# A change to a kernel

A Trainium2 kernel in raw Bass. Each change is traced through the code before it is run; then its result is given, and at the end why.

## The inputs

From the reference program:

~~~python
D_MODEL = 1024
BATCH = 1
SEQ = 256
DEPTH = 2
D_MIX = D_MODEL
POOL_WIDTH = D_MIX // 4
POOL_WINDOWS = (2, 4, 8, 16)
POOL_GROUP_DIM = POOL_WIDTH // len(POOL_WINDOWS)
NSA_WIDTH = D_MIX - POOL_WIDTH
N_Q_HEADS = 8
HEAD_DIM = NSA_WIDTH // N_Q_HEADS
N_KV_GROUPS = 2
HEADS_PER_GROUP = N_Q_HEADS // N_KV_GROUPS
KV_WIDTH = N_KV_GROUPS * HEAD_DIM
N_BRANCHES = 3
CMP_STRIDE = 16
CMP_BLOCK = 2 * CMP_STRIDE
SLC_BLOCK = 64
N_SELECT = 16
WINDOW = 512
Q_BLOCK = 128
D_FF = 2816
D_IN = POOL_WIDTH + NSA_WIDTH + 6 * KV_WIDTH + N_BRANCHES * N_Q_HEADS
ALPHA = (2.0 * DEPTH) ** 0.25
BETA = (8.0 * DEPTH) ** -0.25
LN_EPS = 1e-5
NEG_BIG = -1e30
SEL_BIG = 1e30
GRID_W = 64
CTX_LEN = 256
HEAD_DIM_2 = 64
A_Q_HEADS = 8
A_KV_HEADS = 2
B_HEADS = 4
B_KEY_DIM = 128
B_VAL_DIM = 128
HGRN_CHUNK = 32
C_HEADS = 16
NA_ROWS = 8
NA_COLS = 16
CONV_W = 3
ROPE_THETA = 10000.0
EPS = 1e-6
ATTN_SCALE = HEAD_DIM_2 ** -0.5
HGRN_SCALE = B_KEY_DIM ** -0.5
N_EVEN = (DEPTH + 1) // 2
def setup_inputs(seed=0):
    out = dict(first_inputs(seed))
    for name, value in second_inputs(seed + 1).items():
        if name != "x":
            out[name + "_2"] = value
    return out
def setup_inputs(seed=0):
    import zlib
    import numpy as np
    out = dict(_drawn_inputs(seed))
    spreads = {}
    factors = {'pool_scale': 8.0,
     'cmp_pos_k': 57.01,
     'cmp_pos_v': 8.0,
     'even_q_norm_2': 6.966,
     'even_k_norm_2': 8.0,
     'odd_rpb_2': 8.0,
     'ffn_conv_b_2': 4.206}
    for name, (base, spread) in spreads.items():
        noise = np.random.default_rng([zlib.crc32(name.encode()), seed]).standard_normal(out[name].shape)
        drawn = base * np.exp(spread * noise) if base else spread * noise
        out[name] = jnp.asarray(drawn.astype(out[name].dtype))
    for name, factor in factors.items():
        out[name] = (out[name] * factor).astype(out[name].dtype)
    return out
~~~

## The kernel

This version passes the check below. Parts that the changes do not touch are left out, as marked.

~~~python
from contextlib import ExitStack, contextmanager
import numpy as np
import concourse.bass as bass
from concourse import mybir
class Buffers:
    pass
class Conv:
    def __init__(self, tap, bias):
        self.tap, self.bias = tap, bias
F32 = mybir.dt.float32
F32R = mybir.dt.float32r
ALU = mybir.AluOpType
ACT = mybir.ActivationFunctionType
AX = mybir.AxisListType
ds = bass.ds
P = 128
D = 1024
FT = D // P
S = 256
# ... lines 20 to 23 left out
NF = D_FF // P
# ... lines 25 to 35 left out
KVW = NG * HD
# ... lines 37 to 72 left out
def shape_constants():
# ... lines 74 to 85 left out
    for g, w in enumerate(POOL_WINDOWS):
# ... lines 87 to 99 left out
    for n, h in enumerate(LEVELS):
# ... lines 101 to 105 left out
        if 2 * h <= SUB:
            for d, pairs in enumerate((same & (u % (2 * h) < h) & late, same & (u % (2 * h) >= h) & ~late)):
# ... lines 108 to 161 left out
def params_phase(nc, k, w, ahead):
    names = ["ahead_in", "zeroed", "c_zeroed", "rows_in", "consts_in", "turned", "x_in", "x_turned", "x_used", "par_ready"]
    with ExitStack() as ctx:
# ... lines 165 to 173 left out
        with phase(nc, names) as (block, s):
# ... lines 175 to 208 left out
            def _(act):
# ... lines 210 to 219 left out
                for n, name in enumerate(("c", "c_ctx")):
                    act.activation(k.c_pad[:, :, n], k.par[:, PAR[name]:PAR[name] + FT], ACT.Silu)
# ... lines 222 to 246 left out
def ln_scalar(act, k, s, t, par_g, par_b):
    for tt in range(TT):
# ... lines 249 to 251 left out
        act.activation(t.z[:, tt, BANK:D], k.ps[:, 2 * tt + 1, :], ACT.Identity, bias=t.shift[:, tt:tt + 1],
                       scale=t.rstd[:, tt:tt + 1]).then_inc(s["z1_ready"], 1)
    for f in (0, 1, 4, 5):
        act.wait_ge(s["ln_turned"], f // 2 + 1)
        act.activation(k.x_T[:, f, 0:S], turned(k, f), ACT.Identity, bias=par_b(f), scale=par_g(f))
# ... lines 257 to 266 left out
def ln_buffers(nc, ctx):
    def sb(name, shape):
        return ctx.enter_context(nc.sbuf_tensor(f"{name}_{nc.next_id()}", shape, F32))
# ... lines 270 to 300 left out
        dve.scalar_tensor_tensor(k.x_T[:, f, cols:cols + S], turned(k, f, bank), gain(f), k.x_T[:, f, cols:cols + S],
                                 ALU.mult, ALU.add)
def post_vector(dve, k, s, t, gain, cols, st=0, bank=4):
    post_scale(dve, k, s, t, st)
    post_add(dve, k, s, gain, cols, st, bank)
def first_tiles(nc, ctx):
    got = Buffers()
    got.gu = [ctx.enter_context(nc.sbuf_tensor(f"w_gu{n}_{nc.next_id()}", [P, 2, FT, P], F32)) for n in range(2)]
    got.dn = [ctx.enter_context(nc.sbuf_tensor(f"w_dn{n}_{nc.next_id()}", [P, D], F32)) for n in range(2)]
    return got
def first_loads(tiles, w_gate, w_up, w_down):
    got = []
    for n in range(2):
# ... lines 314 to 320 stand in the diff
    PAIRS = (NF - 8) // 2
# ... lines 322 to 334 stand in the diff
        h_lo = [sb(f"h_lo{n}", [P, S], F32R) for n in range(2)]
        cv = [sb(f"conv{n}", [P, 2, S]) for n in range(2)] if conv else None
        wm = sb("w_mod", [P, 2, MODG, MODW]) if mod else None
        cst = sb("mod_c", [P, MODROWS]) if mod else None
        mod_rows = sb("mod_rows", [P, 2, MODW]) if mod else None
# ... lines 340 to 347 stand in the diff
                if mod:
                    turn(0, True)
                with eng.Fori(0, PAIRS) as j:
                    for n in range(2):
                        step(j * 2 + (4 + n), n, None)
                    if mod:
                        turn(j + 1, False)
                for t in range(NF - 4, NF):
                    step(t, t % 2, t)
            @block.sync
            def _(sp):
                def load_gu(i, n):
# ... lines 360 to 370 left out
                with sp.Fori(0, NF // 2 - 1) as j:
                    for n in range(2):
                        sp.wait_ge(s["gu_split"], j * 2 + n + 1)
                        load_gu(j * 2 + (n + 2), n)
                        sp.wait_ge(s["dn_split"], j * 2 + n + 1)
                        load_dn(j * 2 + (n + 2), n)
                if reloads:
                    sp.wait_ge(s["gu_split"], NF)
                    sp.wait_ge(s["dn_split"], NF)
                load_ahead(sp, s, ahead)
            @block.tensor
            def _(pe):
# ... lines 383 to 393 stand in the diff
                            if p == 0:
                                pe.wait_ge(s["w_hi"], a + 1)
                            if p == 1:
                                pe.wait_ge(s["gate0_split"] if a == 0 else s["gu_split"], 1)
# ... lines 398 to 406 stand in the diff
                    for tt in range(TT):
                        for c in range(2):
                            for p, (h, wt) in enumerate(((h_hi, dn_hi), (h_hi, dn_lo), (h_lo, dn_hi))):
                                last = pe.matmul(k.ps[:, 2 * tt + c, :], h[n][:, tt * P:(tt + 1) * P], wt[n][:, c * BANK:(c + 1) * BANK],
                                                 start=(first and p == 0), stop=(end and p == 2), skip_group_check=True)
                        if end:
                            last.then_inc(s["tile_done"], 1)
                    if not end:
                        last.then_inc(s["down_done"], 1)
                def mod_turn(f, first):
                    pe.wait_ge(s["c_staged"], f + 1)
                    for half in range(2):
                        pe.wait_ge(s[f"wm{half}_in"], f * 16 + 16)
                        for j in range(MODG):
                            last = pe.matmul(k.ps[j * MODROWS:(j + 1) * MODROWS, 6 + half, 0:MODW], cst[:, :], wm[:, half, j, :],
                                             start=first, stop=False, skip_group_check=True)
                        last.then_inc(s["mod_done"], 1)
                def mod_to_columns():
                    pe.wait_ge(s["mod_kept"], 2)
                    for half in range(2):
                        for i in range(MODT):
# ... lines 428 to 435 stand in the diff
                        gate_up(t, n)
                    if mod and fixed == NF - 3:
                        mod_to_columns()
                    if fixed is None or fixed >= 1:
                        down(t - 1, 1 - n, first=(fixed == 1 and not ln))
                if ln:
                    for tt in range(TT):
                        for f in range(FT):
                            pe.matmul(k.ps[:, 2 * tt + f // 4, f % 4 * P:(f % 4 + 1) * P], k.x_T[:, f, tt * P:(tt + 1) * P],
                                      k.alpha[:, :], start=(f % 4 == 0), stop=False, skip_group_check=True)
                tiles(pe, step, mod_turn)
                down(LAST, LAST % 2, end=True)
                turn_tensor(pe, k, s, t_ln.z, s["ln_turned"] if ln else s["po_turned"])
            @block.scalar
            def _(act):
                def hi_gu(t, n, a, fixed):
                    if a == 0:
                        act.wait_ge(gu_in[n], 16 * (fixed - n) + 32 if fixed is not None else (t - n) * 16 + 32)
                    act.activation(gu_hi[n][:, a, :, :], wgu[n][:, a, :, :], ACT.Copy).then_inc(s["w_hi"], 1)
                def hi_dn(t, n, fixed):
                    act.wait_ge(dn_in[n], 8 * (fixed - n) + 16 if fixed is not None else (t - n) * 8 + 16)
                    act.activation(dn_hi[n][:, :], wdn[n][:, :], ACT.Copy).then_inc(s["w_hi"], 1)
# ... lines 458 to 469 stand in the diff
                            act.wait_ge(s["mod_done"], t - (3 - half))
                            load_mod((t - 2) // 2, half)
                    if mod and fixed == NF - 4:
                        act.wait_ge(s["mod_done"], 2 * FT)
                        for half in range(2):
                            act.activation(mod_rows[:, half, :], k.ps[:, 6 + half, 0:MODW], ACT.Copy).then_inc(s["mod_kept"], 1)
                    if more_gu:
                        hi_gu(t + 2, n, 0, None if fixed is None else fixed + 2)
                    if conv is not None:
# ... lines 479 to 484 stand in the diff
                    if more_dn:
                        act.wait_ge(s["down_done"], t)
                        hi_dn(t + 1, 1 - n, None if fixed is None else fixed + 1)
                def load_mod(f, half):
                    act.dma_start(wm[:, half, :, :].rearrange("p j n -> p (j n)"), mod[0](f, half)).then_inc(s[f"wm{half}_in"], 16)
                if mod:
                    for half in range(2):
                        load_mod(0, half)
                for n in range(2):
                    hi_gu(n, n, 0, n)
                    hi_gu(n, n, 1, n)
                for n in range(2):
# ... lines 497 to 503 left out
            def _(pool):
                for f in range(FT):
                    pool.wait_ge(s["x_hi"], f + 1)
                    pool.tensor_tensor(x_lo[:, f, :], src(f), x_hi[:, f, :].bitcast(F32), ALU.subtract).then_inc(s["x_lo"], 1)
# ... lines 508 to 512 left out
            @block.vector
            def _(dve):
                def lo_gu(n, a, made, first=False):
                    dve.wait_ge(s["w_hi"], made)
                    last = dve.tensor_tensor(gu_lo[n][:, a, :, :], wgu[n][:, a, :, :], gu_hi[n][:, a, :, :].bitcast(F32), ALU.subtract)
                    if a == 1:
                        last.then_inc(s["gu_split"], 1)
                    if first:
                        last.then_inc(s["gate0_split"], 1)
                def lo_dn(n, made):
                    dve.wait_ge(s["w_hi"], made)
                    dve.tensor_tensor(dn_lo[n][:, :], wdn[n][:, :], dn_hi[n][:, :].bitcast(F32), ALU.subtract).then_inc(s["dn_split"], 1)
                def step(t, n, fixed):
# ... lines 526 to 543 stand in the diff
                        dve.wait_ge(s["act_done"], t + 1)
                        dve.tensor_tensor(hid[n][:, :], sil[n][:, :], cv[n][:, 0, :], ALU.mult).then_inc(s["h_full"], 1)
                    if more_gu:
                        lo_gu(n, 1, made + 2)
                    dve.wait_ge(s["h_hi"], t + 1)
                    dve.tensor_tensor(h_lo[n][:, :], hid[n][:, :], h_hi[n][:, :].bitcast(F32), ALU.subtract).then_inc(s["h_ready"], 1)
                    if more_dn:
                        lo_dn(1 - n, made + (3 if more_gu else 1))
                    if mod and fixed == NF - 2:
                        dve.wait_ge(s["mod_turned"], 1)
                        for half in range(2):
                            dve.tensor_tensor(mod[1](half), k.ps[:, 6 + half, 0:MODW].rearrange("p (i j s) -> p j i s", i=MODT, j=MODG)[:, :, :, 0:2],
                                              mod[2](half), ALU.add)
                for f in range(FT):
                    dve.tensor_copy(x_hi[:, f, :], src(f)).then_inc(s["x_hi"], 1)
# ... lines 559 to 568 left out
def ffn_both_phase(nc, k, b, w_gate, w_up, w_down, conv, gains, loaded, ahead):
    names = ["gu0_in", "gu1_in", "dn0_in", "dn1_in", "x_hi", "x_lo_early", "x_lo_late", "w_hi", "gate0_split", "gu_split", "dn_split", "gu_done",
             "mid_ready", "mid_step", "act_done", "h_full", "h_hi", "h_ready", "down_done", "pair0_in", "pair1_in", "pair_hi", "pair_lo", "pair_done",
# ... lines 572 to 576 left out
    T = S + CTX
    with ExitStack() as ctx:
        def sb(name, shape, dt=F32):
            return ctx.enter_context(nc.sbuf_tensor(f"{name}_{nc.next_id()}", shape, dt))
        x_hi = nc.alloc_sbuf_tensor_at(f"both_x_hi_{nc.next_id()}", [P, FT, T], F32R, offset=b.y_at)
        x_lo = nc.alloc_sbuf_tensor_at(f"both_x_lo_{nc.next_id()}", [P, FT, T], F32R, offset=b.h_at)
        ctx_hid = b.bias[:, :, :, :].rearrange("p h j c -> p (h j c)")[:, 0:NF * CTX].rearrange("p (i t) -> p i t", t=CTX)
        wgu, wdn = loaded.gu, loaded.dn
        gu_hi = [sb(f"gu_hi{n}", [P, 2, FT, P], F32R) for n in range(2)]
        gu_lo = [sb(f"gu_lo{n}", [P, 2, FT, P], F32R) for n in range(2)]
        dn_hi = [sb(f"dn_hi{n}", [P, D], F32R) for n in range(2)]
        dn_lo = [sb(f"dn_lo{n}", [P, D], F32R) for n in range(2)]
        sil = [sb(f"silu{n}", [P, T]) for n in range(2)]
        hid = [sb(f"hid{n}", [P, S]) for n in range(2)]
# ... lines 591 to 594 left out
        cv = [sb(f"conv{n}", [P, 2, 2, S]) for n in range(2)]
        t_ln = ln_buffers(nc, ctx)
        with phase(nc, names) as (block, s):
            gu_in, dn_in, pair_in = ([s[f"{x}0_in"], s[f"{x}1_in"]] for x in ("gu", "dn", "pair"))
            def gu(n, a):
                return k.ps[:, 4 + 2 * n + a, :]
            def streams(n, a):
                return gu(n, a).rearrange("p (s t) -> p s t", s=2)
# ... lines 603 to 613 left out
            def _(sp):
# ... lines 615 to 617 left out
                with sp.Fori(0, NF // 2 - 1) as j:
                    for n in range(2):
                        i = j * 2 + (n + 2)
                        sp.wait_ge(s["gu_split"], j * 2 + n + 1)
                        sp.dma_start(wgu[n][:, 0, :, :], w_gate[i]).then_inc(gu_in[n], 16)
                        sp.dma_start(wgu[n][:, 1, :, :], w_up[i]).then_inc(gu_in[n], 16)
                        sp.wait_ge(s["dn_split"], j * 2 + n + 1)
                        sp.dma_start(wdn[n][:, :], w_down[i]).then_inc(dn_in[n], 16)
                for i in range(NF // 2):
                    if i < 2:
                        sp.wait_ge(s["gu_split"], NF - 1 + i)
# ... lines 629 to 631 left out
                sp.wait_ge(s["gu_done"], NF)
                load_ahead(sp, s, ahead)
            @block.tensor
            def _(pe):
                def gate_up(t, n):
                    pe.wait_ge(s["gu_split"], t + 1)
                    for a in range(2):
                        for f in range(FT):
                            for p, (wt, x) in enumerate(((gu_hi, x_hi), (gu_hi, x_lo), (gu_lo, x_hi))):
                                last = pe.matmul(gu(n, a), wt[n][:, a, f, :], x[:, f, :], start=(f == 0 and p == 0), stop=(f == FT - 1 and p == 2))
                    last.then_inc(s["gu_done"], 1)
                def first_gate_up():
                    for p, (wt, x) in enumerate(((gu_hi, x_hi), (gu_lo, x_hi), (gu_hi, x_lo))):
                        for a in range(2):
                            if p == 0:
                                pe.wait_ge(s["w_hi"], a + 1)
                            if p == 1:
                                pe.wait_ge(s["gate0_split"] if a == 0 else s["gu_split"], 1)
                            for f in range(FT):
                                if a == 0 and p == 0:
                                    pe.wait_ge(s["x_hi"], f + 1)
                                if a == 0 and p == 2:
                                    pe.wait_ge(s["x_lo_early"] if f < HF else s["x_lo_late"], f % HF + 1)
                                last = pe.matmul(gu(0, a), wt[0][:, a, f, :], x[:, f, :], start=(f == 0 and p == 0),
                                                 stop=(f == FT - 1 and p == 2), skip_group_check=True)
                    last.then_inc(s["gu_done"], 1)
                def down(t, n, first=False, end=False):
                    pe.wait_ge(s["dn_split"], t + 1)
                    pe.wait_ge(s["h_ready"], t + 1)
                    for tt in range(TT):
                        for c in range(2):
                            for p, (h, wt) in enumerate(((h_hi, dn_hi), (h_hi, dn_lo), (h_lo, dn_hi))):
                                last = pe.matmul(k.ps[:, 2 * tt + c, :], h[n][:, tt * P:(tt + 1) * P], wt[n][:, c * BANK:(c + 1) * BANK],
                                                 start=(first and p == 0), stop=(end and p == 2), skip_group_check=True)
# ... lines 666 to 669 left out
                def step(t, n, fixed):
                    if fixed is None or fixed >= 2:
                        pe.wait_ge(s["h_full"], t - 1)
# ... lines 673 to 676 left out
                    if fixed is None or fixed >= 1:
                        down(t - 1, 1 - n, first=(fixed == 1))
                def down_pair(i):
                    n, end = i % 2, i == NF // 2 - 1
                    pe.wait_ge(s["pair_lo"], i + 1)
                    for tt in range(TT):
                        for a in range(2):
                            for c in range(2):
                                for p, (h, wt) in enumerate(((ch_hi, gu_hi), (ch_hi, gu_lo), (ch_lo, gu_hi))):
                                    last = pe.matmul(k.ps[:, 4 + 2 * tt + c, :], h[n][:, a, tt * P:(tt + 1) * P],
                                                     pair(wt, n)[:, a, c * BANK:(c + 1) * BANK], start=(i == 0 and a == 0 and p == 0),
                                                     stop=(end and a == 1 and p == 2), skip_group_check=True)
# ... lines 689 to 694 left out
                pe.wait_ge(s["h_full"], NF)
# ... lines 696 to 703 left out
            def _(act):
                def hi_gu(t, n, a, fixed):
                    if a == 0:
                        act.wait_ge(gu_in[n], 16 * (fixed - n) + 32 if fixed is not None else (t - n) * 16 + 32)
                    act.activation(gu_hi[n][:, a, :, :], wgu[n][:, a, :, :], ACT.Copy).then_inc(s["w_hi"], 1)
                def hi_dn(t, n, fixed):
                    act.wait_ge(dn_in[n], 8 * (fixed - n) + 16 if fixed is not None else (t - n) * 8 + 16)
                    act.activation(dn_hi[n][:, :], wdn[n][:, :], ACT.Copy).then_inc(s["w_hi"], 1)
                def hi_pair(i):
# ... lines 713 to 716 left out
                    for a in range(2):
                        act.activation(pair(gu_hi, n)[:, a, :], pair(wgu, n)[:, a, :], ACT.Copy).then_inc(s["pair_hi"], 1)
                    act.activation(ch_hi[n][:, :, :], ctx_hid[:, 2 * i:2 * i + 2, :], ACT.Copy).then_inc(s["pair_hi"], 1)
                def step(t, n, fixed):
                    more_gu = fixed is None or fixed + 2 <= LAST
                    more_dn = fixed is None or 1 <= fixed < LAST
                    act.wait_ge(s["gu_done"], t + 1)
                    for a in range(2):
                        act.activation(cv[n][:, a, :, :].rearrange("p s t -> p (s t)"), gu(n, a), ACT.Identity, bias=conv.bias(t, a),
                                       scale=conv.tap(1, t, a)).then_inc(s["mid_ready"], 1)
                    if more_gu:
                        hi_gu(t + 2, n, 0, None if fixed is None else fixed + 2)
                    act.wait_ge(s["mid_step"], t * 4 + 4)
                    act.activation(sil[n][:, :], cv[n][:, 1, :, :].rearrange("p s t -> p (s t)"), ACT.Silu).then_inc(s["act_done"], 1)
                    if more_gu:
                        hi_gu(t + 2, n, 1, None if fixed is None else fixed + 2)
                    act.wait_ge(s["h_full"], t + 1)
                    act.activation(h_hi[n][:, :], hid[n][:, :], ACT.Copy).then_inc(s["h_hi"], 1)
                    if more_dn:
                        act.wait_ge(s["down_done"], t)
                        hi_dn(t + 1, 1 - n, None if fixed is None else fixed + 1)
                    if fixed is not None and fixed >= NF - 2:
# ... lines 739 to 750 left out
            def _(pool):
                for f in range(HF):
                    pool.wait_ge(s["x_hi"], f + 1)
                    pool.tensor_tensor(x_lo[:, f, :], b.h_T[:, f, :], x_hi[:, f, :].bitcast(F32), ALU.subtract).then_inc(s["x_lo_early"], 1)
            @block.vector
            def _(dve):
                def lo_gu(n, a, made, first=False):
                    dve.wait_ge(s["w_hi"], made)
                    last = dve.tensor_tensor(gu_lo[n][:, a, :, :], wgu[n][:, a, :, :], gu_hi[n][:, a, :, :].bitcast(F32), ALU.subtract)
                    if a == 1:
                        last.then_inc(s["gu_split"], 1)
                    if first:
                        last.then_inc(s["gate0_split"], 1)
                def lo_dn(n, made):
                    dve.wait_ge(s["w_hi"], made)
                    dve.tensor_tensor(dn_lo[n][:, :], wdn[n][:, :], dn_hi[n][:, :].bitcast(F32), ALU.subtract).then_inc(s["dn_split"], 1)
                def lo_pair(i):
                    n = i % 2
                    for a in range(2):
                        dve.wait_ge(s["pair_hi"], 3 * i + a + 1)
                        dve.tensor_tensor(pair(gu_lo, n)[:, a, :], pair(wgu, n)[:, a, :], pair(gu_hi, n)[:, a, :].bitcast(F32), ALU.subtract)
# ... lines 772 to 774 left out
                def step(t, n, fixed):
                    more_gu = fixed is None or fixed + 2 <= LAST
                    more_dn = fixed is None or 1 <= fixed < LAST
                    made = 6 if fixed == 0 else t * 3 + 5
                    dve.wait_ge(s["mid_ready"], t * 2 + 2)
                    for a in range(2):
                        dve.scalar_tensor_tensor(cv[n][:, a, :, 1:S], streams(n, a)[:, :, 0:S - 1], conv.tap(0, t, a),
                                                 cv[n][:, a, :, 1:S], ALU.mult, ALU.add).then_inc(s["mid_step"], 1)
                    for a in range(2):
                        dve.wait_ge(s["mid_step"], t * 4 + (a + 1))
                        dve.scalar_tensor_tensor(cv[n][:, a, :, 0:S - 1], streams(n, a)[:, :, 1:S], conv.tap(2, t, a),
                                                 cv[n][:, a, :, 0:S - 1], ALU.mult, ALU.add).then_inc(s["mid_step"], 1)
                    if more_gu:
                        lo_gu(n, 0, made + 1)
                    dve.wait_ge(s["act_done"], t + 1)
                    dve.tensor_tensor(ctx_hid[:, t:t + 1, :] if fixed is not None else ctx_hid[:, ds(t, 1), :], sil[n][:, S:T].unsqueeze(1),
                                      cv[n][:, 0, 1:2, :], ALU.mult)
                    dve.tensor_tensor(hid[n][:, :], sil[n][:, 0:S], cv[n][:, 0, 0, :], ALU.mult).then_inc(s["h_full"], 1)
# ... lines 793 to 795 left out
                    dve.tensor_tensor(h_lo[n][:, :], hid[n][:, :], h_hi[n][:, :].bitcast(F32), ALU.subtract).then_inc(s["h_ready"], 1)
                    if more_dn:
                        lo_dn(1 - n, made + (3 if more_gu else 1))
                    if fixed is not None and fixed >= NF - 2:
                        lo_pair(fixed - (NF - 2))
                for f in range(FT):
                    dve.tensor_copy(x_hi[:, f, :], b.h_T[:, f, :]).then_inc(s["x_hi"], 1)
                for a in range(2):
                    lo_gu(0, a, a + 1, first=(a == 0))
                for f in range(HF, FT):
                    dve.wait_ge(s["x_hi"], f + 1)
                    dve.tensor_tensor(x_lo[:, f, :], b.h_T[:, f, :], x_hi[:, f, :].bitcast(F32), ALU.subtract).then_inc(s["x_lo_late"], 1)
# ... lines 808 to 818 left out
def out_phase(nc, k, chunks, ln=None, post=None, ahead=(), stream=None, raw=None):
    names = ["w0_in", "w1_in", "w2_in", "hi_made", "lo_made", "chunk_done", "ahead_in"] + (LN_SEMS if ln else POST_SEMS)
    LAST = len(chunks) - 1
    SLOTS = 3
    with ExitStack() as ctx:
        def sb(name, shape):
            return ctx.enter_context(nc.sbuf_tensor(f"{name}_{nc.next_id()}", shape, F32R))
        w_hi, w_lo = sb("out_w_hi", [P, SLOTS, D]), sb("out_w_lo", [P, SLOTS, D])
        y_hi, y_lo = sb("out_y_hi", [P, SLOTS, S]), sb("out_y_lo", [P, SLOTS, S])
        t = ln_buffers(nc, ctx)
        if stream is not None:
            chunks = [(y, raw[:, n % SLOTS, :]) for n, y in enumerate(chunks)]
        with phase(nc, names) as (block, s):
            @block.sync
            def _(sp):
                if stream is not None:
# ... lines 835 to 841 left out
            def _(pe):
                if ln:
                    for tt in range(TT):
                        for f in range(FT):
                            pe.matmul(k.ps[:, 2 * tt + f // 4, f % 4 * P:(f % 4 + 1) * P], k.x_T[:, f, tt * P:(tt + 1) * P],
                                      k.alpha[:, :], start=(f % 4 == 0), stop=False, skip_group_check=True)
                for n, (y, _) in enumerate(chunks):
                    rows, m = y.shape[0], n % SLOTS
                    pe.wait_ge(s["lo_made"], n + 1)
                    for tt in range(TT):
                        for c in range(2):
                            for p, (a, b) in enumerate(((y_hi, w_hi), (y_hi, w_lo), (y_lo, w_hi))):
                                last = pe.matmul(k.ps[:, 2 * tt + c, :], a[0:rows, m, tt * P:(tt + 1) * P], b[0:rows, m, c * BANK:(c + 1) * BANK],
                                                 start=(n == 0 and p == 0 and not ln), stop=(n == LAST and p == 2), skip_group_check=True)
# ... lines 856 to 861 left out
            def _(act):
                for n, (y, moving) in enumerate(chunks):
# ... lines 864 to 867 left out
                    if stream is not None:
                        act.wait_ge(s[f"w{m}_in"], n // SLOTS * 16 + 16)
                    act.activation(w_hi[0:rows, m, :], moving, ACT.Copy).then_inc(s["hi_made"], 1)
# ... lines 871 to 875 left out
            def _(dve):
                for n, (y, moving) in enumerate(chunks):
# ... lines 878 to 880 left out
                    dve.tensor_tensor(w_lo[0:rows, m, :], moving, w_hi[0:rows, m, :].bitcast(F32), ALU.subtract).then_inc(s["lo_made"], 1)
# ... lines 882 to 892 left out
def mixer1_project(nc, k, m, w, l):
# ... lines 894 to 896 left out
    with ExitStack() as ctx:
        def sb(name, shape, dt=F32):
            return ctx.enter_context(nc.sbuf_tensor(f"{name}_{nc.next_id()}", shape, dt))
        w_q = sb("w_in_q", [P, FT, NH * HD])
        x_hi, x_lo = sb("mix_x_hi", [P, FT, S], F32R), sb("mix_x_lo", [P, FT, S], F32R)
        w_hi, w_lo = sb("mix_w_hi", [P, 2, FT, KVW], F32R), sb("mix_w_lo", [P, 2, FT, KVW], F32R)
# ... lines 903 to 913 left out
        with phase(nc, names) as (block, s):
# ... lines 915 to 935 left out
            def _(pe):
# ... lines 937 to 992 left out
                for g in range(NG):
                    last = pe.matmul(k.ps[0:NC, 7, g * HD:(g + 1) * HD], hidden[:, 1, g, :], w2[:, 1, :], start=True, stop=True,
                                     skip_group_check=True)
                last.then_inc(s["cmp_done"], 1)
            @block.scalar
            def _(act):
                def hi(i):
                    if i >= 2:
                        piece_used(act, i - 2)
                    act.activation(w_hi[:, i % 2, :, :], piece(i), ACT.Copy).then_inc(s["piece_hi"], 1)
                for f in range(FT):
                    act.activation(x_hi[:, f, :], k.x_T[:, f, 0:S], ACT.Copy).then_inc(s["x_hi"], 1)
# ... lines 1005 to 1034 left out
            def _(dve):
                def lo(i):
                    dve.wait_ge(s["piece_hi"], i + 1)
                    dve.tensor_tensor(w_lo[:, i % 2, :, :], piece(i), w_hi[:, i % 2, :, :].bitcast(F32), ALU.subtract).then_inc(s["piece_lo"], 1)
                for f in range(FT):
                    dve.wait_ge(s["x_hi"], f + 1)
# ... lines 1041 to 1068 left out
def mixer1_attend(nc, k, m, w, l):
# ... lines 1070 to 1075 left out
    with ExitStack() as ctx:
        def sb(name, shape):
            return ctx.enter_context(nc.sbuf_tensor(f"{name}_{nc.next_id()}", shape, F32))
# ... lines 1079 to 1087 left out
        with phase(nc, names) as (block, s):
# ... lines 1089 to 1109 left out
            def _(pe):
                with pe.Fori(0, HPG // 2) as j:
                    def compressed(h):
# ... lines 1113 to 1115 left out
                        for u, (g, tt) in enumerate(SET):
                            pe.matmul(c_bank[:, u, :], q_st[:, h, g, tt * P:(tt + 1) * P], m.kc_T[:, g, :], start=True, stop=False,
                                      skip_group_check=True)
                            last = pe.matmul(c_bank[:, u, :], k.ident[:, :], k.cmp_mask[:, tt, :], start=False, stop=True, skip_group_check=True)
                        last.then_inc(s["c_done"], 1)
                    def compressed_turn(h):
                        pe.wait_ge(s["c_ready"], j * 2 + (h + 1))
# ... lines 1123 to 1127 left out
                    def scores(u):
# ... lines 1129 to 1132 left out
                        for b, key in enumerate((m.ks_T, m.kw_T)):
                            pe.matmul(s_bank(u)[:, b, 0:n], q_st[:, u // NS, g, tt * P:(tt + 1) * P], key[:, g, 0:n], start=True, stop=False,
                                      skip_group_check=True)
                            last = pe.matmul(s_bank(u)[:, b, n - P:n], k.ident[:, :], k.causal[:, :], start=False, stop=True,
                                             skip_group_check=True)
# ... lines 1138 to 1172 left out
            def _(dve):
                with dve.Fori(0, HPG // 2) as j:
                    def compressed(h):
# ... lines 1176 to 1182 left out
                        dve.tensor_tensor(ec[:, :, :], ec[:, :, :], rs_c[:, :].unsqueeze(2).broadcast_to([P, NS, NC]),
                                          ALU.mult).then_inc(s["c_ready"], 1)
                    for u in range(NU + 1):
                        if u < NU and u % NS == 0:
                            dve.wait_ge(s["c_done"], j * 2 + (u // NS + 1))
                            dve.tensor_reduce(nmax_c[:, :], c_bank, AX.X, ALU.max, negate=True).then_inc(s["c_max"], 1)
                        if u < NU:
                            n = (UNITS[u][1] + 1) * P
                            dve.wait_ge(s["s_done"], j * NU + (u + 1))
                            dve.tensor_reduce(nmax[:, u % 3, :], s_bank(u)[:, :, 0:n], AX.X, ALU.max, negate=True).then_inc(s["max_ready"], 1)
# ... lines 1193 to 1245 left out
def mixer1(nc, k, w, l, m, ffn_ahead):
    with ExitStack() as ctx:
        def sb(name, shape):
            return ctx.enter_context(nc.sbuf_tensor(f"{name}_{nc.next_id()}", shape, F32))
# ... lines 1250 to 1312 left out
def prenorm_phase(nc, k, b, l, ffn, streams, ahead=(), first=False, bias=None):
# ... lines 1314 to 1318 left out
    with ExitStack() as ctx:
        def sb(name, shape):
            return ctx.enter_context(nc.sbuf_tensor(f"{name}_{nc.next_id()}", shape, F32))
# ... lines 1322 to 1324 left out
        with phase(nc, names) as (block, s):
# ... lines 1326 to 1365 left out
            def _(pe):
# ... lines 1367 to 1370 left out
                for tt in range(NT):
                    last = pe.matmul(k.ps[:, 0, tt:tt + 1], sq[:, 6, tt * P:(tt + 1) * P], k.eps[:, 2:3], start=True, stop=True,
                                     skip_group_check=True)
# ... lines 1374 to 1414 left out
def gqa_buffers(nc, ctx, w):
    def sb(name, shape):
        return ctx.enter_context(nc.sbuf_tensor(f"{name}_{nc.next_id()}", shape, F32))
# ... lines 1418 to 1430 left out
def gqa_project(nc, k, b, m, hgrn):
# ... lines 1432 to 1434 left out
    with ExitStack() as ctx:
        def sb(name, shape):
            return ctx.enter_context(nc.sbuf_tensor(f"{name}_{nc.next_id()}", shape, F32))
# ... lines 1438 to 1441 left out
        with phase(nc, names) as (block, s):
# ... lines 1443 to 1477 left out
            def _(dve):
                c = Chain(dve, s["step"])
                half = HD2 // 2
                for tt in range(2 * TT):
                    qk = m.qk[:, tt, :].rearrange("p (h d) -> p h d", d=HD2)
                    dve.wait_ge(s["sq_done"], tt + 1)
                    dve.reduce_sum(ss[:, :], sq[:, :].rearrange("p (h d) -> p h d", d=HD2), AX.X).then_inc(s["ss_done"], 1)
# ... lines 1485 to 1505 left out
def gqa_attend(nc, k, b, m, ahead):
# ... lines 1507 to 1512 left out
    with ExitStack() as ctx:
        def sb(name, shape):
            return ctx.enter_context(nc.sbuf_tensor(f"{name}_{nc.next_id()}", shape, F32))
# ... lines 1516 to 1519 left out
        with phase(nc, names) as (block, s):
# ... lines 1521 to 1579 left out
            def _(dve):
# ... lines 1581 to 1588 left out
                for u in range(NU + 1):
                    if u < NU:
                        dve.wait_ge(s["s_done"], u + 1)
                        dve.tensor_reduce(nmax[:, u % 2, :], SC(u), AX.X, ALU.max, negate=True).then_inc(s["max_ready"], 1)
# ... lines 1593 to 1623 left out
def odd_attend(nc, k, b, w, wq, spare, ahead):
# ... lines 1625 to 1632 left out
    with ExitStack() as ctx:
        def sb(name, shape, dt=F32):
            return ctx.enter_context(nc.sbuf_tensor(f"{name}_{nc.next_id()}", shape, dt))
        h_hi, h_lo = sb("odd_h_hi", [P, FT, S + CTX], F32R), sb("odd_h_lo", [P, FT, S + CTX], F32R)
        w_hi, w_lo = (sb(f"odd_w_{x}", [P, 3, FT, 2, P], F32R) for x in ("hi", "lo"))
        T = S + CTX
# ... lines 1639 to 1645 left out
        with phase(nc, names) as (block, s):
# ... lines 1647 to 1744 left out
            def _(dve):
                def split(item, p):
                    dve.wait_ge(s["w_hi"], split_count(item, p))
                    dve.tensor_tensor(w_lo[:, item, :, p % 2, :], wq[p % 2][:, item, :, :], w_hi[:, item, :, p % 2, :].bitcast(F32),
                                      ALU.subtract).then_inc(s["w_lo"], 1)
                def softmax(u):
# ... lines 1751 to 1756 left out
                    dve.tensor_reduce(nmax[:, :], SC, AX.X, ALU.max, negate=True).then_inc(s["max_ready"], 1)
# ... lines 1758 to 1784 left out
            def _(act):
                def split(item, p):
# ... lines 1787 to 1789 left out
                    act.activation(w_hi[:, item, :, p % 2, :], wq[p % 2][:, item, :, :], ACT.Copy).then_inc(s["w_hi"], 1)
# ... lines 1791 to 1842 left out
def hgrn_buffers(nc, ctx, w):
    def sb(name, shape):
        return ctx.enter_context(nc.sbuf_tensor(f"{name}_{nc.next_id()}", shape, F32))
# ... lines 1846 to 1854 left out
WRING = 3
# ... lines 1856 to 1860 left out
def hgrn_phase(nc, k, b, w, m, ahead):
# ... lines 1862 to 1872 left out
    SLOTS = [(K0, 0), (K0, 1), (K1, 0), (K1, 1), (Q, 0), (Q, 1), (VG01, 0), (VG01, 1), (VG23, 0), (VG23, 1)]
    LAST = BH - 1
    with ExitStack() as ctx:
        def sb(name, shape, dt=F32):
            return ctx.enter_context(nc.sbuf_tensor(f"{name}_{nc.next_id()}", shape, dt))
# ... lines 1878 to 1880 left out
        w_hi, w_lo = sb("hgrn_w_hi", [P, FT, WRING, P], F32R), sb("hgrn_w_lo", [P, FT, WRING, P], F32R)
# ... lines 1882 to 1901 left out
        with phase(nc, names) as (block, s):
# ... lines 1903 to 1944 left out
            def _(pe):
# ... lines 1946 to 1986 left out
                def scores(i, u):
# ... lines 1988 to 2003 left out
                    for i2 in range(2):
                        key, qry = ends(d, 2 * i2 * SUB, SUB)
                        pe.matmul(END_PS[u % 2][key, 0:SUB], kd[:, u % 2, NLV - 2, key], qd[:, u % 2, NLV - 2, qry], start=True, stop=True,
                                  skip_group_check=True)
                    key, qry = ends(d, 0, 2 * SUB)
                    pe.matmul(END_PS[u % 2][key, SUB:3 * SUB], kd[:, u % 2, NLV - 1, key], qd[:, u % 2, NLV - 1, qry], start=True, stop=True,
                              skip_group_check=True).then_inc(s["sc_done"], 1)
                def values(i, u):
# ... lines 2012 to 2018 left out
                    pe.matmul(k.ps[:, O, tt * P:(tt + 1) * P], pr[:, u % 2, :], values_of(i, tt), start=False, stop=False,
                              skip_group_check=True).then_inc(s["pv_done"], 1)
# ... lines 2021 to 2074 left out
            def _(act):
                def split(h, j):
# ... lines 2077 to 2082 left out
                    act.activation(w_hi[:, :, p % WRING, :], wh[:, p % RAWRING, :, :], ACT.Copy).then_inc(s["w_hi"], 1)
# ... lines 2084 to 2108 left out
                def silus(h):
                    act.wait_ge(s["proj_used"], 5 * h + 5)
                    flat_q = q[:, h % 2, :, :].rearrange("p t d -> p (t d)")
                    act.activation(flat_q, flat_q, ACT.Silu).then_inc(s["silu_done"], 1)
                    act.activation(gates_of(h), gates_of(h), ACT.Silu).then_inc(s["silu_done"], 1)
# ... lines 2114 to 2230 left out
            def _(dve):
                def split(h, j):
                    p = 5 * h + j
                    dve.wait_ge(s["w_hi"], p + 1)
# ... lines 2235 to 2270 left out
                def probs(i, u):
# ... lines 2272 to 2278 left out
                    dve.reduce_sum(prc[:, u % 2, :], pm[:, u % 2, :].rearrange("p (n t) -> p t n", t=SUB), AX.X).then_inc(s["p_ready"], 1)
# ... lines 2280 to 2331 left out
def out_both_phase(nc, k, b, l, stream, raw):
    names = ["w0_in", "w1_in", "w2_in", "w3_in", "hi_made", "lo_made"] + POST_SEMS
    SLOTS = OUT_SLOTS
    BEHIND = 3
    with ExitStack() as ctx:
        def sb(name, shape, dt=F32R):
            return ctx.enter_context(nc.sbuf_tensor(f"{name}_{nc.next_id()}", shape, dt))
        w_hi, w_lo = sb("both_w_hi", [P, FT, D]), sb("both_w_lo", [P, FT, D])
# ... lines 2340 to 2343 left out
        with phase(nc, names) as (block, s):
# ... lines 2345 to 2371 left out
            def _(act):
                for n in range(FT):
                    act.activation(y_hi[:, n, :], b.y_T[:, n, :], ACT.Copy)
                    act.wait_ge(s[f"w{n % SLOTS}_in"], n // SLOTS * 16 + 16)
                    act.activation(w_hi[:, n, :], raw[:, n % SLOTS, :], ACT.Copy).then_inc(s["hi_made"], 1)
# ... lines 2377 to 2379 left out
            def _(dve):
                for n in range(FT):
                    dve.wait_ge(s["hi_made"], n + 1)
                    dve.tensor_tensor(y_lo[:, n, :], b.y_T[:, n, :], y_hi[:, n, :].bitcast(F32), ALU.subtract)
                    dve.tensor_tensor(w_lo[:, n, :], raw[:, n % SLOTS, :], w_hi[:, n, :].bitcast(F32), ALU.subtract).then_inc(s["lo_made"], 1)
                for st in range(2):
                    post_vector(dve, k, s, t[st], gain(st), st * S, st, 0)
def second_block(nc, k, w):
    with ExitStack() as ctx:
        def sb(stack, name, shape):
            return stack.enter_context(nc.sbuf_tensor(f"{name}_{nc.next_id()}", shape, F32))
# ... lines 2391 to 2396 left out
        def ffn(l, streams, ahead=()):
            up = w["ffn_w_up_2"][l].rearrange("(f p) (a i n) -> a i p f n", p=P, a=2, n=P)
            weights = up[0], up[1], w["ffn_w_down_2"][l].rearrange("(i p) n -> i p n", p=P)
            conv = Conv(
                tap=lambda n, i, a: k.par[:, ds(i + (conv_col(l, n) + a * NF), 1)],
# ... lines 2402 to 2440 left out
def build(nc, w, out):
    with ExitStack() as ctx:
        def sb(name, shape):
            return ctx.enter_context(nc.sbuf_tensor(f"{name}_{nc.next_id()}", shape, F32))
        k = Buffers()
        k.ps = ctx.enter_context(nc.psum_tensor("ps", [P, 8, BANK], F32))
# ... lines 2447 to 2541 left out
~~~

## The check

Each version is built for the chip and then run in the instruction-level simulator with its race detector on. The run must end, and the outputs must be finite and agree with the reference within bounds. A version can fail by a data race, a semaphore race, a deadlock, NaN or inf, wrong values, a read of memory that it has not written, or a refusal by the build. The simulator fills memory that was never written with NaN and refuses most reads of bytes that still belong to an earlier tile.

## Change 1, to the kernel above

~~~diff
--- before.py
+++ after.py
@@ -314,7 +314,7 @@
         got += [(tiles.gu[n][:, 0, :, :], w_gate[n]), (tiles.gu[n][:, 1, :, :], w_up[n]), (tiles.dn[n][:, :], w_down[n])]
     return got
 def ffn_phase(nc, k, w_gate, w_up, w_down, src, ln=None, conv=None, post=None, mod=None, loaded=None, ahead=(), reloads=False):
-    names = ["gu0_in", "gu1_in", "dn0_in", "dn1_in", "x_hi", "x_lo", "w_hi", "gate0_split", "gu_split", "dn_split", "gu_done", "mid_ready",
+    names = ["gu0_in", "gu1_in", "dn0_in", "dn1_in", "x_hi", "x_lo", "w_hi", "gate0_split", "gu_split", "dn_split", "gu_done", "c_ready", "mid_ready",
              "mid_step", "act_done", "h_full", "h_hi", "h_ready", "down_done", "ahead_in", "wm0_in", "wm1_in", "c_staged", "mod_done", "mod_kept", "mod_turned"]
     names += LN_SEMS if ln else POST_SEMS
     LAST = NF - 1
@@ -322,13 +322,15 @@
     with ExitStack() as ctx:
         def sb(name, shape, dt=F32):
             return ctx.enter_context(nc.sbuf_tensor(f"{name}_{nc.next_id()}", shape, dt))
-        x_hi, x_lo = sb("x_hi", [P, FT, S], F32R), sb("x_lo", [P, FT, S], F32R)
+        x_both = sb("x_hi_lo", [P, FT, 2, S], F32R)
+        x_hi, x_lo = x_both[:, :, 0, :], x_both[:, :, 1, :]
         tiles_in = loaded or first_tiles(nc, ctx)
         wgu, wdn = tiles_in.gu, tiles_in.dn
         gu_hi = [sb(f"gu_hi{n}", [P, 2, FT, P], F32R) for n in range(2)]
         gu_lo = [sb(f"gu_lo{n}", [P, 2, FT, P], F32R) for n in range(2)]
         dn_hi = [sb(f"dn_hi{n}", [P, D], F32R) for n in range(2)]
         dn_lo = [sb(f"dn_lo{n}", [P, D], F32R) for n in range(2)]
+        c = [sb(f"gu_sum{n}", [P, 2, S]) for n in range(2)]
         sil = [sb(f"silu{n}", [P, S]) for n in range(2)]
         hid = [sb(f"hid{n}", [P, S]) for n in range(2)]
         h_hi = [sb(f"h_hi{n}", [P, S], F32R) for n in range(2)]
@@ -340,8 +342,8 @@
         t_ln = ln_buffers(nc, ctx)
         with phase(nc, names) as (block, s):
             gu_in, dn_in = [s["gu0_in"], s["gu1_in"]], [s["dn0_in"], s["dn1_in"]]
-            def gu(n):
-                return k.ps[:, 4 + n, :].rearrange("p (a t) -> p a t", a=2)
+            def gu(a):
+                return k.ps[:, 4 + a, :].rearrange("p (h t) -> p h t", h=2)
             def tiles(eng, step, turn):
                 for t in range(4):
                     step(t, t % 2, t)
@@ -383,11 +385,12 @@
                 def gate_up(t, n):
                     pe.wait_ge(s["gu_split"], t + 1)
                     for a in range(2):
+                        pe.wait_ge(s["c_ready"], t * 2 + (a - 1))
                         for f in range(FT):
-                            for p, (wt, x) in enumerate(((gu_hi, x_hi), (gu_hi, x_lo), (gu_lo, x_hi))):
-                                last = pe.matmul(gu(n)[:, a, :], wt[n][:, a, f, :], x[:, f, :], start=(f == 0 and p == 0),
-                                                 stop=(f == FT - 1 and p == 2), skip_group_check=True)
-                    last.then_inc(s["gu_done"], 1)
+                            pe.matmul(gu(a), gu_hi[n][:, a, f, :], x_both[:, f, :, :], start=(f == 0), stop=False, skip_group_check=True)
+                            last = pe.matmul(gu(a)[:, 0, :], gu_lo[n][:, a, f, :], x_hi[:, f, :], start=False, stop=(f == FT - 1),
+                                             skip_group_check=True)
+                        last.then_inc(s["gu_done"], 1)
                 def first_gate_up():
                     for p, (wt, x) in enumerate(((gu_hi, x_hi), (gu_lo, x_hi), (gu_hi, x_lo))):
                         for a in range(2):
@@ -398,9 +401,10 @@
                             for f in range(FT):
                                 if a == 0 and p != 1:
                                     pe.wait_ge(s["x_hi"] if p == 0 else s["x_lo"], f + 1)
-                                last = pe.matmul(gu(0)[:, a, :], wt[0][:, a, f, :], x[:, f, :], start=(p == 0 and a == 0 and f == 0),
+                                last = pe.matmul(gu(a)[:, p // 2, :], wt[0][:, a, f, :], x[:, f, :], start=(p == 0 and f == 0),
                                                  stop=(f == FT - 1 and p == 2), skip_group_check=True)
-                    last.then_inc(s["gu_done"], 1)
+                            if p == 2:
+                                last.then_inc(s["gu_done"], 1)
                 def down(t, n, first=False, end=False):
                     pe.wait_ge(s["dn_split"], t + 1)
                     pe.wait_ge(s["h_ready"], t + 1)
@@ -428,8 +432,6 @@
                             last = pe.transpose(k.ps[:, 6 + half, i * P:(i + 1) * P], mod_rows[:, half, i * P:(i + 1) * P], k.ident[:, :])
                     last.then_inc(s["mod_turned"], 1)
                 def step(t, n, fixed):
-                    if fixed is None or fixed >= 2:
-                        pe.wait_ge(s["h_full"], t - 1)
                     if fixed == 0:
                         first_gate_up()
                     else:
@@ -458,12 +460,13 @@
                 def step(t, n, fixed):
                     more_gu = fixed is None or fixed + 2 <= LAST
                     more_dn = fixed is None or 1 <= fixed < LAST
-                    act.wait_ge(s["gu_done"], t + 1)
+                    act.wait_ge(s["c_ready"], t * 2 + 1)
                     if conv is None:
-                        act.activation(sil[n][:, :], gu(n)[:, 0, :], ACT.Silu).then_inc(s["act_done"], 1)
+                        act.activation(sil[n][:, :], c[n][:, 0, :], ACT.Silu).then_inc(s["act_done"], 1)
                     else:
                         for a in range(2):
-                            act.activation(cv[n][:, a, :], gu(n)[:, a, :], ACT.Identity, bias=conv.bias(t, a),
+                            act.wait_ge(s["c_ready"], t * 2 + (a + 1))
+                            act.activation(cv[n][:, a, :], c[n][:, a, :], ACT.Identity, bias=conv.bias(t, a),
                                            scale=conv.tap(1, t, a)).then_inc(s["mid_ready"], 1)
                     if mod and fixed is None and n == 0:
                         for half in range(2):
@@ -479,6 +482,7 @@
                         act.wait_ge(s["mid_step"], t * 4 + 4)
                         act.activation(sil[n][:, :], cv[n][:, 1, :], ACT.Silu).then_inc(s["act_done"], 1)
                     if more_gu:
+                        act.wait_ge(s["c_ready"], t * 2 + 2)
                         hi_gu(t + 2, n, 1, None if fixed is None else fixed + 2)
                     act.wait_ge(s["h_full"], t + 1)
                     act.activation(h_hi[n][:, :], hid[n][:, :], ACT.Copy).then_inc(s["h_hi"], 1)
@@ -526,18 +530,23 @@
                     more_gu = fixed is None or fixed + 2 <= LAST
                     more_dn = fixed is None or 1 <= fixed < LAST
                     made = 6 if fixed == 0 else t * 3 + 5
+                    for a in range(2):
+                        dve.wait_ge(s["gu_done"], t * 2 + (a + 1))
+                        dve.reduce_sum(c[n][:, a, :], gu(a).rearrange("p h t -> p t h"), AX.X).then_inc(s["c_ready"], 1)
                     if conv is not None:
+                        dve.wait_ge(s["c_ready"], t * 2 + 2)
                         dve.wait_ge(s["mid_ready"], t * 2 + 2)
                         for a in range(2):
-                            dve.scalar_tensor_tensor(cv[n][:, a, 1:S], gu(n)[:, a, 0:S - 1], conv.tap(0, t, a),
+                            dve.scalar_tensor_tensor(cv[n][:, a, 1:S], c[n][:, a, 0:S - 1], conv.tap(0, t, a),
                                                      cv[n][:, a, 1:S], ALU.mult, ALU.add).then_inc(s["mid_step"], 1)
                         for a in range(2):
                             dve.wait_ge(s["mid_step"], t * 4 + (a + 1))
-                            dve.scalar_tensor_tensor(cv[n][:, a, 0:S - 1], gu(n)[:, a, 1:S], conv.tap(2, t, a),
+                            dve.scalar_tensor_tensor(cv[n][:, a, 0:S - 1], c[n][:, a, 1:S], conv.tap(2, t, a),
                                                      cv[n][:, a, 0:S - 1], ALU.mult, ALU.add).then_inc(s["mid_step"], 1)
                     else:
+                        dve.wait_ge(s["c_ready"], t * 2 + 2)
                         dve.wait_ge(s["act_done"], t + 1)
-                        dve.scalar_tensor_tensor(hid[n][:, :], sil[n][:, :], 0.5, gu(n)[:, 1, :], ALU.mult, ALU.mult).then_inc(s["h_full"], 1)
+                        dve.scalar_tensor_tensor(hid[n][:, :], sil[n][:, :], 0.5, c[n][:, 1, :], ALU.mult, ALU.mult).then_inc(s["h_full"], 1)
                     if more_gu:
                         lo_gu(n, 0, made + 1)
                     if conv is not None:
~~~

### Trace

1. The hunks in order.
 - `names` gains `c_ready`.
 - `x_hi`, `x_lo` become slices of one `x_both` [P, 8, 2, 256] F32R. New `c[n]` is [P, 2, 256] F32, two slots, 4 KiB per partition.
 - `gu(n)` (bank 4+n, halves = gate/up) becomes `gu(a)` (bank 4+a, halves = h).
 - `gate_up` waits `c_ready`, issues one 512-column matmul plus one 256-column matmul per f, and raises `gu_done` once per a.
 - `first_gate_up` writes `gu(a)[:, p // 2, :]`, starts at `p == 0 and f == 0` for each a, and raises `gu_done` twice.
 - The PE step loses `h_full >= t - 1`.
 - ACT waits `c_ready` in place of `gu_done`, reads `c[n]`, and gains a wait before the second `hi_gu`.
 - DVE adds two `reduce_sum` with `c_ready` increments, then reads `c[n]`.

2. Operands. `x_both[:, f, :, :]` holds 2 x 256 adjacent fp32r elements, and `gu(a)` is 512 fp32 = 2048 bytes. The Trainium skill's PSUM page limits a matmul output to one bank of 512 fp32, which is met exactly. The AP slices keep dim 0 as the partition dim, and `x_hi[:, f, :].bitcast(F32)` still addresses 256 adjacent elements. The `reduce_sum` reads PSUM once, as [P, 256, 2], and writes fp32 [P, 256] to SBUF. That is legal for VectorE, and no narrow dtype accumulates. The later `scalar_tensor_tensor` operands are SBUF tensors starting at partition 0.

3. Who writes `x_both` before it is read? DVE copies `x_hi[:, f, :]` and Pool writes `x_lo[:, f, :]` under the slice names. `first_gate_up` waits `x_hi` up to 8 at p=0 and `x_lo` up to 8 at p=2, both on a=0. Every later `gate_up` follows on the PE queue, so the joint read of both halves finds written bytes.

4. Accumulation bits in `gate_up`. For a=0, f=0, the 512-column matmul with start clears bank 4 and writes both halves. `gu_lo * x_hi` then adds into half 0, whose bits are set. f=1..7 add to both halves. Half 0 is hi·hi + lo·hi and half 1 is hi·x_lo. Their sum is the old three-product sum.

5. Accumulation bits in `first_gate_up`. p=0 has p//2=0: bank 4 starts at f=0, then bank 5 starts at its own f=0. p=1 also has index 0 and adds. p=2 has index 1: the half's bits were cleared by the start and not set since, so f=0 overwrites and f=1..7 add. The old `a == 0` condition was right for one shared bank; without it each of the two banks is now cleared. No stale data enters. Stop flags cover only one half in both routines, but the skill's PSUM page says `last_mm` has no observable effect, and `skip_group_check=True` is set on each.

6. Can PE overwrite a bank before DVE has summed it? Tile t half a brings `c_ready` to 2t+a+1. PE at tile t needs tile t-1 half a: 2(t-1)+a+1 = 2t+a-1, which is `t * 2 + (a - 1)`. At t=1 the waits are 1 and 2; at t=10, 19 and 20; at t=21, 41 and 42. Tile 0 takes the other routine and has no predecessor. While DVE sums bank 5 PE may write bank 4, a different bank, so there is no collision.

7. `gu_done` counts. PE raises it to 2t+a+1, and DVE waits `t * 2 + (a + 1)`: 1, 2 at t=0 and 43, 44 at t=21. In `first_gate_up` the a=0 increment sits on its p=2, f=7 matmul, after p=0 and p=1 have written bank 4. The printed `ffn_phase` lines have no other reader of `gu_done`; the SP wait for NF belongs to `ffn_both_phase`. Each of the two counts has one incrementing engine.

8. Does the removed `h_full` wait leave a hole? It protected tile t-2's gate/up values in PSUM, including the late read by DVE. Those values now sit in `c[n]`, and the only PSUM reader is `reduce_sum`, fenced in step 6. `h_hi[n]` is rewritten by ACT at tile t after `c_ready >= 2t+1`. That implies `gate_up(t)` half 0 finished, and `down(t-2)` precedes it on PE, where matmuls complete in program order by the skill. DVE's `h_lo[n]` write has the same cover through `gu_done`. The hole closes.

9. Reuse of `c[n]`. DVE rewrites it at t after reads at t-2. In the plain form ACT read half 0 before raising `act_done`, which DVE awaited at t-2. In the convolution form ACT's two reads precede `mid_ready` 2(t-2)+2, also awaited. DVE's own reads lie earlier on its strict FIFO, and DVE then awaits `h_hi`, which follows its `h_full`. DVE's read after its own write has `c_ready >= t * 2 + 2` in both branches, which the skill's warning about same-engine reads after writes requires.

10. Weight buffers. ACT overwrites `gu_hi[n][:, 0]` after `c_ready >= 2t+1`: PE half 0 of tile t is done. It overwrites half 1 only after the added `t * 2 + 2`, exactly the hole the earlier increment would open in the plain form. DVE's `lo_gu` calls follow both `gu_done` waits. SP reloads `wgu` by `gu_split`, unchanged.

11. `sil`, `cv`, `hid`. ACT waited `h_full >= t-1` in step t-2 before reusing `sil[n]` and `cv[n]`. DVE waited `h_hi >= t-1` before reusing `hid[n]`. These do not depend on the removed PE wait.

12. Could a cycle form? PE `gate_up(t)` needs the sums of tile t-1, which stand at the head of DVE step t-1 and need only `gate_up(t-1)`. ACT step t needs the sums of t. DVE ends step t-1 waiting for `hi_dn(t)`, which needs `down(t-2)`; PE issues that right after `gate_up(t-1)`, and it needs nothing later than step t-2 products. At t=0 the sums need `first_gate_up`, fed by the splits and `x_lo`. At t=1 `gate_up` waits `gu_split` 2, from the DVE prelude whose lines are left out. At t=21 nothing later is awaited. No cycle appears.

13. Other places. Modulation stays in banks 6 and 7, down products in 0 to 3. `w_hi` ordering on ACT is unchanged, so `made` (6, then 3t+5) holds. Inner `for c in range(2)` in `down` is local and does not hide the new `c` list. Growth is 4 KiB; the total cannot be formed from the printed lines. One extra semaphore joins a list of about 26 plus the tail names.

14. Weighing. No fault was met. The riskiest new access is PE's restart of bank 4+a while DVE still needs it, closed by `pe.wait_ge(s["c_ready"], t * 2 + (a - 1))`. The next is ACT's early rewrite of the up half of `gu_hi`, closed by `act.wait_ge(s["c_ready"], t * 2 + 2)`. What remains is unseen space and left-out lines; the forecast is a pass.

Verdict before the run: it passes the check (chance of passing: 86 in 100).

### Result

The version passed the check. It also gave the right result on a Trainium2 chip.

## Why change 1 passed

A near version failed with a data race:

~~~text
RaceCondition: Single-core race (core 0)
READ(gu_sum0_253) without proper synchronization with prior op WRITE(gu_sum0_253) which is DVE instruction #26, but this READ is only synchronized with DVE instructions through #25.
Prior Instruction I-1335 : DVE TensorReduce wait:S[gu_done_282]>=2 out=[dt.float32@gu_sum0_253_set+256:[[512, 128], [1, 256]]] in=[dt.float32@ps_set+2560:[[4096, 128], [1, 256], [256, 2]]] op=AluOpType.add axis=AxisListType.X  update:S[c_ready_283]++1
[cut]
~~~

From that version to this one:

~~~diff
--- before.py
+++ after.py
@@ -535,4 +535,5 @@
                         dve.reduce_sum(c[n][:, a, :], gu(a).rearrange("p h t -> p t h"), AX.X).then_inc(s["c_ready"], 1)
                     if conv is not None:
+                        dve.wait_ge(s["c_ready"], t * 2 + 2)
                         dve.wait_ge(s["mid_ready"], t * 2 + 2)
                         for a in range(2):
@@ -544,4 +545,5 @@
                                                      cv[n][:, a, 0:S - 1], ALU.mult, ALU.add).then_inc(s["mid_step"], 1)
                     else:
+                        dve.wait_ge(s["c_ready"], t * 2 + 2)
                         dve.wait_ge(s["act_done"], t + 1)
                         dve.scalar_tensor_tensor(hid[n][:, :], sil[n][:, :], 0.5, c[n][:, 1, :], ALU.mult, ALU.mult).then_inc(s["h_full"], 1)
~~~

The easiest place to break is inside the Vector queue. `reduce_sum` writes `c[n]`, and the same engine soon reads it in `scalar_tensor_tensor`. Sharing a queue does not make that safe: the Trainium skill's VectorE page says the pipeline drain does not make a same-engine read after a write safe, and that a semaphore does.

The line that keeps it right is `dve.wait_ge(s["c_ready"], t * 2 + 2)`, present in both branches. Each `reduce_sum` raises `c_ready` by 1, so 2t+2 is reached only when both halves of tile t have landed.

The near version lacks exactly those two lines. Its message names the prior write I-1335, a DVE `TensorReduce` waiting `gu_done` >= 2, with output at `gu_sum0` +256 and PSUM input at +2560. In elements, 2560 is 5 x 512, bank 5, so this is a=1 of tile 0. The read was synchronised only through DVE instruction #25, while the write is #26. The reading instruction is cut. The two lines that mend it are waits on DVE alone, and the convolution branch is already ordered through `mid_ready`, so it is the plain branch's `hid[n]` instruction, which reads `c[n][:, 1, :]`. There ACT raises `act_done` after only `c_ready >= t * 2 + 1`, so `act_done` covers the first half's sum and not the second.

In the convolution branch ACT waits for both halves before `mid_ready` reaches 2t+2, so the added wait there repeats an order already given.

The trace in hindsight. The forecast was right. Step 9 decided it: it names `c_ready >= t * 2 + 2` in both branches and ties it to the same-engine read after write. Step 14 ranks the PSUM restart and the `gu_hi` rewrite as riskiest and leaves out this wait, the one whose absence the near run punished.

Step 8's "DVE's `h_lo[n]` write has the same cover through `gu_done`" holds, since `down(t-2)` precedes `gate_up(t)` on PE. 

Steps 12 and 13 rested partly on left-out lines: the DVE prelude's splits and the space total. The pass settles both for the build and the simulator, and the chip run gave the right result.

To carry over. When PSUM reads are replaced by a Vector-written SBUF sum that the Vector engine itself reads next, check that a semaphore covers every half of the sum; a signal from ScalarE covers only the halves ScalarE waited for.
